# A change to a kernel

A Trainium2 kernel in Tile. Each change is traced through the code before it is run; then its result is given, and at the end why.

## The inputs

From the reference program:

~~~python
D_MODEL = 1024
BATCH = 1
SEQ = 256
DEPTH = 1
GRID_W = 64
CTX_LEN = 256
HEAD_DIM = 64
A_HEADS = 8
A_KV_HEADS = 2
A_GROUP = A_HEADS // A_KV_HEADS
WINDOW = 128
BLOCK = 128
A_SCALE = HEAD_DIM ** -0.5
MLA_HEADS = 8
MLA_NOPE = 64
MLA_ROPE = 32
MLA_V = 64
MLA_Q_LORA = 384
MLA_KV_LORA = 256
MLA_SCALE = (MLA_NOPE + MLA_ROPE) ** -0.5
A_Q_W = A_HEADS * HEAD_DIM
A_KV_W = A_KV_HEADS * HEAD_DIM
PROJ_SPLITS = (A_Q_W, A_Q_W + A_KV_W, A_Q_W + 2 * A_KV_W, A_Q_W + 2 * A_KV_W + MLA_Q_LORA,
               A_Q_W + 2 * A_KV_W + MLA_Q_LORA + MLA_KV_LORA)
PROJ_WIDTH = A_Q_W + 2 * A_KV_W + MLA_Q_LORA + MLA_KV_LORA + MLA_ROPE
MIX_WIDTH = A_HEADS * HEAD_DIM + MLA_HEADS * MLA_V
N_EXPERTS = 32
TOP_K = 4
D_FF = 1024
SWIGLU_LIMIT = 7.0
SWIGLU_ALPHA = 1.702
MOE_BLOCK = 256
ROPE_BASE = 10000.0
EPS = 1e-6
NEG_INF = -1e30
kernel_name = 'hybrid_swa_mla_moe_dit_layer'
_drawn_inputs = setup_inputs
def setup_inputs(seed: int = 0) -> dict:
    key = jax.random.key(seed)
    ks = jax.random.split(key, 24)
    f32 = jnp.float32
    L, D = DEPTH, D_MODEL
    def nrm(k, shape, scale):
        return jax.random.normal(k, shape, f32) * scale
    return {
        'x': nrm(ks[0], (BATCH, SEQ, D), 1.0),
        'c': nrm(ks[1], (BATCH, D), 1.0),
        'ctx': nrm(ks[2], (BATCH, CTX_LEN, D), 1.0),
        'c_ctx': nrm(ks[3], (D,), 1.0),
        'w_ada': nrm(ks[4], (L, D, 6 * D), 0.5 * D ** -0.5),
        'b_ada': nrm(ks[5], (L, 6 * D), 0.02),
        'g_mix_pre': 1.0 + nrm(ks[6], (L, D), 0.1),
        'g_mix_post': 1.0 + nrm(ks[7], (L, D), 0.1),
        'w_in': nrm(ks[8], (L, D, PROJ_WIDTH), D ** -0.5),
        'sink': nrm(ks[9], (L, A_HEADS), 1.0),
        'g_q_a': 1.0 + nrm(ks[10], (L, MLA_Q_LORA), 0.1),
        'w_uq': nrm(ks[11], (L, MLA_Q_LORA, MLA_HEADS * (MLA_NOPE + MLA_ROPE)), MLA_Q_LORA ** -0.5),
        'g_kv_a': 1.0 + nrm(ks[12], (L, MLA_KV_LORA), 0.1),
        'w_ukv': nrm(ks[13], (L, MLA_KV_LORA, MLA_HEADS * (MLA_NOPE + MLA_V)), MLA_KV_LORA ** -0.5),
        'w_o': nrm(ks[14], (L, MIX_WIDTH, D), MIX_WIDTH ** -0.5),
        'g_ffn_pre': 1.0 + nrm(ks[15], (L, D), 0.1),
        'g_ffn_post': 1.0 + nrm(ks[16], (L, D), 0.1),
        'w_router': nrm(ks[17], (L, D, N_EXPERTS), D ** -0.5),
        'b_router': nrm(ks[18], (L, N_EXPERTS), 0.01),
        'w_gate_up': nrm(ks[19], (L, N_EXPERTS, D, 2 * D_FF), D ** -0.5),
        'b_gate_up': nrm(ks[20], (L, N_EXPERTS, 2 * D_FF), 0.02),
        'w_down': nrm(ks[21], (L, N_EXPERTS, D_FF, D), D_FF ** -0.5),
        'b_down': nrm(ks[22], (L, N_EXPERTS, D), 0.02),
    }
def setup_inputs(seed=0):
    import zlib
    import numpy as np
    out = dict(_drawn_inputs(seed))
    spreads = {}
    factors = {'sink': 8.0, 'b_gate_up': 8.0, 'b_down': 8.0, 'g_q_a': 3.477, 'b_router': 4.927}
    for name, (base, spread) in spreads.items():
        noise = np.random.default_rng([zlib.crc32(name.encode()), seed]).standard_normal(out[name].shape)
        drawn = base * np.exp(spread * noise) if base else spread * noise
        out[name] = jnp.asarray(drawn.astype(out[name].dtype))
    for name, factor in factors.items():
        out[name] = (out[name] * factor).astype(out[name].dtype)
    return out
~~~

## The kernel

This version passes the check below. Parts that the changes do not touch are left out, as marked.

~~~python
from contextlib import ExitStack
import concourse.bass as bass
import concourse.tile as tile
from concourse import mybir
from concourse._compat import with_exitstack
F32 = mybir.dt.float32
F32R = mybir.dt.float32r
BF16 = mybir.dt.bfloat16
I32 = mybir.dt.int32
U32 = mybir.dt.uint32
AF = mybir.ActivationFunctionType
ALU = mybir.AluOpType
AX = mybir.AxisListType
PSUM = bass.MemoryType.PSUM
SP = mybir.EngineType.SP
P = 128
D = 1024
KD = D // P
T = 256
NT = T // P
E = 32
TOPK = 4
FF = 1024
CAP = 64
# ... lines 25 to 31 stand in the diff
LIMIT = 7.0
ALPHA = 1.702
A_SCALE = 64 ** -0.5
B_SCALE = 96 ** -0.5
NEG = -1e30
HEADS_A = [0, 4, 1, 5, 2, 6, 3, 7]
C_ID = 0
C_FOLD = C_ID + P
C_M0 = C_FOLD + CAP
C_M1 = C_M0 + P
C_TRI = C_M1 + P
C_IOTA = C_TRI + P
C_I96 = C_IOTA + P
C_E32 = C_I96 + 3 * E
C_THR = C_E32 + E
C_EV = C_THR + 1
C_ONE = C_EV + 1
C_END = C_ONE + P
R_CA, R_SA, R_CB, R_SB = 0, 64, 128, 160
R_SINK = 192
# ... lines 52 to 59 stand in the diff
W0, W1, W2, W3 = 16, 4, 16, 6
@with_exitstack
def layer_kernel(ctx, tc, x, cx, cc, wadr, bada, grows, win0, winB, winC, winD, wuqa, wuqb, wukv, wo, wr, wexp, bgu, bgx, bdn, cols, rows, consts, out):
    nc = tc.nc
    V, S, G, PE = nc.vector, nc.scalar, nc.gpsimd, nc.tensor
    cst = ctx.enter_context(tc.tile_pool(name="cst", bufs=1))
    ring = ctx.enter_context(tc.tile_pool(name="ring", bufs=R1))
    sm = ctx.enter_context(tc.tile_pool(name="sm", bufs=2))
    def slot():
        return ring.tile([P, 2048], F32, name="slot", tag="slot")
    def held(i):
        return cst.tile([P, 2048], F32, name="slot2", tag=f"held{i}")
    xt = [cst.tile([P, D], F32, name=f"xt{t}") for t in range(NT)]
    con = cst.tile([P, C_END], F32, name="con")
    col = cst.tile([P, G_END], F32, name="col")
    ccs = cst.tile([P, KD, 2], F32, name="ccs")
    posm = [cst.tile([P, E], F32, name=f"posm{t}") for t in range(NT)]
    wtok = [cst.tile([P, E], F32, name=f"wtok{t}") for t in range(NT)]
    vpost = cst.tile([P, D], F32, name="vpost")
    stM = ExitStack()
    stM.enter_context(tc.manual_schedule(engines={SP}))
    nc.sync.dma_start(ccs, cc)
    nc.sync.dma_start(con, consts)
    ident = con[:, C_ID:C_ID + P]
    fold = con[:, C_FOLD:C_FOLD + CAP]
    iota = con[:, C_IOTA:C_IOTA + P]
    mh = cst.tile([P, 8], F32, name="mh")
    G.memset(mh, -0.5)
    ident_b = cst.tile([P, P], BF16, name="ident_b")
    V.tensor_copy(ident_b, ident)
    tri_b = cst.tile([P, P], BF16, name="tri_b")
    V.tensor_copy(tri_b, con[:, C_TRI:C_TRI + P])
    ones_b = cst.tile([P, P], BF16, name="ones_b")
    V.memset(ones_b, 1.0)
    def rsqrt_mean(ss, n, r2=None):
        r = sm.tile([P, 1], F32, name="rstd", bufs=4)
        V.tensor_scalar(r, ss, 1.0 / n, EPS, op0=ALU.mult, op1=ALU.add)
        if r2 is None:
            r2 = sm.tile([P, 1], F32, name="rstd2", bufs=4)
        G.tensor_tensor(r2, r, mh[:, 0:1], op=ALU.pow)
        return r2
    flip = [0]
    def evac(o, i):
# ... lines 103 to 105 left out
        else:
            S.copy(o, i)
    def split(hi, lo, src, late=False, eng=V):
        a = S.copy(hi, src)
        b = eng.tensor_tensor(lo, src, hi.bitcast(F32), op=ALU.subtract)
# ... lines 111 to 113 left out
    def mm3(o, lhs, rhs, start, stop):
        lh, ll = lhs
        rh, rl = rhs
        PE.matmul(o, lh, rh, start=start, stop=False, skip_group_check=True)
        PE.matmul(o, lh, rl, start=False, stop=False, skip_group_check=True)
        PE.matmul(o, ll, rh, start=False, stop=stop, skip_group_check=True)
# ... lines 120 to 123 left out
    pqa = stA.enter_context(tc.tile_pool(name="pqa", bufs=1))
    stB = ExitStack()
    pq = stB.enter_context(tc.tile_pool(name="pq", bufs=1))
    stC = ExitStack()
    pc = stC.enter_context(tc.tile_pool(name="pc", bufs=1))
    stP = ExitStack()
    ps = stP.enter_context(tc.tile_pool(name="ps", bufs=1, space=PSUM))
    stQ = ExitStack()
    psb = stQ.enter_context(tc.tile_pool(name="psb", bufs=1, space=PSUM))
# ... lines 133 to 139 left out
    S.copy(onesr, con[:, C_ONE:C_ONE + P])
    mask_b = pqa.tile([P, 2 * P], BF16, name="mask_b")
    V.tensor_copy(mask_b, con[:, C_M0:C_M0 + 2 * P])
    row = pqa.tile([P, NT, R_END], F32, name="row")
# ... lines 144 to 149 left out
    ex = sm.tile([P, KD, 2], F32, name="ex", bufs=1)
    S.activation(ex, ccs, AF.Exp, scale=-1.0)
    V.tensor_scalar(ex, ex, 1.0, None, op0=ALU.add)
    V.reciprocal(ex, ex)
    silu = cst.tile([P, KD, 2], F32, name="silu")
    V.tensor_tensor(silu, ccs, ex, op=ALU.mult)
    silu4 = cst.tile([P, KD, 4], F32R, name="silu4")
    siluz = cst.tile([P, KD, 4], F32, name="siluz")
    V.memset(siluz, 0.0)
    V.tensor_copy(siluz[:, :, 0:2], silu)
    S.copy(silu4[:, :, 0:2], silu)
    V.tensor_tensor(silu4[:, :, 2:4], silu, silu4.bitcast(F32)[:, :, 0:2], op=ALU.subtract)
    mod = cst.tile([P, 2, KD, 2], F32, name="mod")
    st1 = ExitStack()
    p1 = st1.enter_context(tc.tile_pool(name="p1", bufs=1, side="right"))
    def load_ada(i):
        w = slot().rearrange("p (k c) -> p k c", c=D)
# ... lines 167 to 173 left out
    scr = slot().rearrange("p (j d) -> p j d", j=2)
    def norm_r(w, j, late=False):
        src = toks[w][j][0]
        ss = sm.tile([P, 1], F32, name="ss", bufs=4)
        a = S.activation(scr[:, j], src, AF.Square, accum_out=ss)
# ... lines 179 to 181 left out
    def norm_t(w, j, r):
        src = toks[w][j][0]
        xn = src if w == 0 else scr[:, j]
        V.tensor_scalar(xn, src, r, None, op0=ALU.mult)
        for g in range(2):
            p_ = ptp()
            for k in range(4):
                PE.transpose(p_[:, k], xn[:, (g * 4 + k) * P:(g * 4 + k + 1) * P], ident)
            S.copy(xraw[2 * w + g][:, :, j], p_)
    def fetch(src, n):
        w = slot()
        nc.sync.dma_start(w[:, 0:n], src)
        return w
    def units(tags):
        def load(src, n, use, late=False, eng=V, w=None):
            if w is None:
                w = fetch(src, n)
            m = n // len(use)
            r = []
            for i, q in enumerate(use):
                ei = eng[i] if isinstance(eng, tuple) else eng
                pool, bufs = tags[q]
                pr = pool.tile([P, 2, 1152], F32R, name="ws" + q, tag="ws" + q, bufs=bufs)
                pr = [pr[:, 0, 0:m], pr[:, 1, 0:m]]
                split(pr[0], pr[1], w[:, i * m:(i + 1) * m], late, ei)
                r.append(pr)
            return r
        return load
# ... lines 210 to 222 left out
    def ada_mm(ch, s, last):
# ... lines 224 to 231 left out
        for k in range(2):
            for q in range(2):
                for n in range(2):
                    PE.matmul(pad[ch][n], silu4[:, 2 * s + k], us[k][q][:, n * 512:(n + 1) * 512],
                              start=(s == 0 and k == 0 and q == 0), stop=(last and k == 1 and q == 1),
                              skip_group_check=True)
# ... lines 238 to 256 left out
    V.tensor_tensor(mod, pmt[:, :, :, 0:2], col[:, G_ADA:G_ADA + 16].rearrange("p (a k) -> p a k", a=2)[:, :, :, None]
                    .to_broadcast([P, 2, KD, 2]), op=ALU.add)
    V.tensor_tensor(mod, mod, pmt[:, :, :, 2:4], op=ALU.add)
    asc = cst.tile([P, KD, 2], F32, name="asc")
    V.scalar_tensor_tensor(asc, mod[:, 1], 1.0, col[:, G_MPRE:G_MPRE + 8][:, :, None].to_broadcast([P, KD, 2]),
                           op0=ALU.add, op1=ALU.mult)
    hTs = []
    def mod_x(w):
        which = toks[w][0][1]
        hi = cst.tile([P, KD, 2, P], F32R, name=f"hTh{w}", tag=f"big{w}")
        for k in range(KD):
            xf = xraw[2 * w + k // 4][:, k % 4]
            sc, bi = asc[:, k, which:which + 1], mod[:, 0, k, which:which + 1]
            V.tensor_scalar(xf, xf, sc, bi, op0=ALU.mult, op1=ALU.add)
            S.copy(hi[:, k], xf)
            (G if k % 4 == 3 else V).tensor_tensor(hTl[w][:, k], xf, hi.bitcast(F32)[:, k], op=ALU.subtract)
        hTs.append((hi, hTl[w]))
# ... lines 274 to 278 left out
    wB = kview(load1(winB[0], 1152, "a", True) + load1(winB[1], 1152, "b", True, G), 288)
# ... lines 280 to 284 left out
    kTg = [kv_[:, 0:512], kv_[:, 512:1024]]
    qTg = [x_.rearrange("p (t j c) -> p t j c", t=NT, c=P) for x_ in halves(1024, 2)]
    def proj(w, ws, n):
        p_ = [pmm((P, n)) for j in range(2)]
# ... lines 289 to 292 left out
    def rope(pool, o, i, cos, sin, h, nh):
        a = pool.tile([P, nh, 2, h], F32, name=f"ra{h}{nh}", tag=f"ra{h}", bufs=1)
        b = pool.tile([P, nh, 2, h], F32, name=f"rb{h}{nh}", tag=f"rb{h}", bufs=1)
        cb = cos.rearrange("p (a h) -> p a h", h=h)[:, None].to_broadcast([P, nh, 2, h])
        V.tensor_tensor(a, i, cb, op=ALU.mult)
        for j in range(2):
            sb = sin.rearrange("p (a h) -> p a h", h=h)[:, j][:, None].to_broadcast([P, nh, h])
            V.tensor_tensor(b[:, :, j], i[:, :, 1 - j], sb, op=ALU.mult)
        o = a if o is None else o
        V.tensor_tensor(o, a, b, op=ALU.add)
        return o
    def lowrank(p_, n, dst, sl, gcol):
        ss = sm.tile([P, 1], F32, name="ss", bufs=4)
        cn = pc.tile([P, 384], F32, name="cn")
        S.activation(cn[:, 0:n], p_, AF.Square, accum_out=ss)
        r = rsqrt_mean(ss, n)
        V.tensor_scalar(cn[:, 0:n], p_, r, None, op0=ALU.mult)
        m = n // P
        pt = ptp((P, m, P))
        for k in range(m):
            PE.transpose(pt[:, k], cn[:, k * P:(k + 1) * P], ident)
        for k in range(m):
            g = col[:, gcol + k:gcol + k + 1]
            if dst is cqT:
                S.activation(dst[:, sl, k], pt[:, k], AF.Copy, scale=g)
                continue
            S.activation(dst[0][:, sl, k], pt[:, k], AF.Copy, scale=g)
            V.scalar_tensor_tensor(dst[1][:, sl, k], pt[:, k], g, dst[0].bitcast(F32)[:, sl, k], op0=ALU.mult,
                                   op1=ALU.subtract)
    def stage_b(i, p_):
        t = i - 2
        pv = p_[:, 128:256].rearrange("p (h d) -> p h d", h=2)
        S.copy(vg[:, i], pv)
        kag = pc.tile([P, 2, 2, 32], F32, name="kag")
        kin = p_[:, 0:128].rearrange("p (h a d) -> p h a d", h=2, a=2)
        if t >= 0:
            rope(pc, kag, kin, row[:, t, R_CA:R_CA + 64], row[:, t, R_SA:R_SA + 64], 32, 2)
            rope(sm, krt[:, i].rearrange("p (h a d) -> p h a d", h=1, a=2),
# ... lines 331 to 336 left out
        PE.transpose(pt, kag.rearrange("p h a d -> p (h a d)"), ident)
        split(kTg[0][:, i * P:(i + 1) * P], kTg[1][:, i * P:(i + 1) * P], pt)
    def stage_a(t, p_):
# ... lines 340 to 343 left out
        for j in range(4):
            PE.transpose(pt[:, j], qf[:, j * P:(j + 1) * P], ident)
        split(qTg[0][:, t], qTg[1][:, t], pt)
    ones_f = con[:, C_ONE:C_ONE + P]
    ada_n = [0]
    ada_q = []
    def ada_load(pool=None):
        ch, s = divmod(ada_n[0], 4)
        ada_n[0] += 1
        if s == 0:
            G.memset(accs[ch], 0.0)
            nc.sync.dma_start(accs[ch][0:1], bada[ch:ch + 1])
        w = slot() if pool is None else pool.tile([P, 2048], F32, name="ax", tag="ax", bufs=1)
        w = w.rearrange("p (k c) -> p k c", c=D)
        nc.sync.dma_start(w, wadr[8 + ch * 4 + s].rearrange("p (k c) -> p k c", c=D))
        ada_q.append((ch, s, w))
    def ada_do(n=1):
        for _ in range(n):
            ch, s, w = ada_q.pop(0)
            a = accs[ch]
            for k in range(2):
                sk = silu[:, 2 * s + k, 0:1]
                if (ch, s, k) in ADA_G:
                    S.activation(w[:, k], w[:, k], AF.Copy, scale=sk)
                    G.tensor_tensor(a, a, w[:, k], op=ALU.add)
                else:
                    V.scalar_tensor_tensor(a, w[:, k], sk, a, op0=ALU.mult, op1=ALU.add)
# ... lines 371 to 375 left out
        for j, p_ in enumerate(proj(w, wC, 256)):
# ... lines 377 to 386 left out
        for j, p_ in enumerate(proj(w, wB, 288)):
# ... lines 388 to 392 left out
    pA = proj(1, wA, 512)
    ada_do()
    ada_load(p1)
    pD = proj(1, wD, 384)
    ada_do()
    for j in range(2):
        stage_a(j, pA[j])
    for j in range(2):
        lowrank(pD[j], 384, cqT, j, G_QA)
    ws = kview(load1(None, 1024, "a", w=fkv), 512)
    def up(i, p_, ws):
        for k in range(2):
            mm3(p_, (ckvT[0][:, i, k], ckvT[1][:, i, k]), ws[k], k == 0, k == 1)
        return p_
    pk = [up(i, prow() if i < 2 else pmm(), ws) for i in range(4)]
    st1.close()
    stC.close()
    st2 = ExitStack()
    p2 = ctx.enter_context(tc.tile_pool(name="p2", bufs=1, side="right", reuse_waits="tile"))
    kTm = [[cst.tile([P, 4, 4 * P], F32R, name=f"kTm{i}", tag=f"big{i}") for i in range(2)],
           [p2.tile([P, 4, 4 * P], F32R, name=f"kTl{i}", tag=f"k{i}") for i in range(2)]]
    qTm = [p2.tile([P, 2, NT, 4, P], F32R, name=f"qTm{i}", tag=f"q{i}") for i in range(2)]
    av = st2.enter_context(tc.tile_pool(name="av", bufs=1, side="right", reuse_waits="tile"))
# ... lines 416 to 423 stand in the diff
        S.copy(k96[:, :, 0:64], pk[i].rearrange("p (h d) -> p h d", h=8))
        for g in range(2):
            pt = ptp((96, 4, P))
            for j in range(4):
                PE.transpose(pt[:, j], k96[:, g * 4 + j], ident)
            ks = slice(i * P, (i + 1) * P)
            split(kTm[0][g][0:96, :, ks], kTm[1][g][0:96, :, ks], pt)
    wq = [fuq[0][:, 0:768], fuq[0][:, 768:1536], fuq[1][:, 0:768]]
    q96 = {}
    def q_up(n, t):
        if n == 0:
            q96[t] = pqa.tile([P, 8, 96], F32, name="q96", tag="ct", bufs=2)
        pq_ = prow((P, 4, 96))
        for k in range(3):
            PE.matmul(pq_, cqT[:, t, k], wq[k][:, n * 384:(n + 1) * 384], start=(k == 0), stop=(k == 2))
        S.copy(q96[t][:, n * 4:n * 4 + 4, 0:64], pq_[:, :, 0:64])
        rope(sm, q96[t][:, n * 4:n * 4 + 4, 64:96].rearrange("p h (a d) -> p h a d", a=2),
             pq_[:, :, 64:96].rearrange("p h (a d) -> p h a d", a=2), row[:, t, R_CB:R_CB + 32],
             row[:, t, R_SB:R_SB + 32], 16, 4)
        pt = ptp((96, 4, P))
        for j in range(4):
            PE.transpose(pt[:, j], q96[t][:, n * 4 + j], ident)
        split(qTm[n][0:96, 0, t], qTm[n][0:96, 1, t], pt)
    wv = []
    def v_split():
        r = slot().bitcast(F32R)
        split(r[:, 0:1024], r[:, 1024:2048], fuq[1][:, 768:1792])
        wv.extend([[r[:, k * 512:(k + 1) * 512], r[:, 1024 + k * 512:1536 + k * 512]] for k in range(2)])
    def v_up(i):
        pv = up(i, prow(), wv).rearrange("p (h d) -> p h d", h=8)
        S.copy(vm[:, i], pv)
    y = []
    def open_y():
        stQ.close()
        psy = stP.enter_context(tc.tile_pool(name="psy", bufs=1, space=PSUM, reuse_waits="tile"))
# ... lines 459 to 461 left out
    def load_wo(i):
        w = slot()
        nc.sync.dma_start(w, wo[i])
        for k in range(2):
            wov[2 * i + k] = w[:, k * 1024:(k + 1) * 1024]
    vmix = accs[0]
    rb = cst.tile([P, E], F32, name="rb")
    vcol = cst.tile([P, 2, KD], F32, name="vcol")
    wrb = accs[1][:, 0:KD * E].rearrange("p (k e) -> p k e", e=E)
    gs_ = {}
    def spread0(ch):
        gs_[ch] = slot()
        S.dma_start(gs_[ch][:, 0:D], bass.AP(tensor=grows.tensor, offset=grows.offset + (0 if ch == 0 else 1) * D,
                                             ap=[[0, P], [1, D]]))
    def spread1(ch):
        a, gs = accs[ch], gs_[ch]
        for n in range(2):
            sl = slice(n * 512, (n + 1) * 512)
            p_ = pmm((P, 512))
            PE.matmul(p_, ones_f, a[:, sl], start=True, stop=True)
            V.tensor_tensor(a[:, sl], p_, gs[:, sl], op=ALU.mult)
    def column(ch):
        p_ = pmm((P, KD))
        for k in range(KD):
            PE.matmul(p_[:, k:k + 1], accs[ch][:, k * P:(k + 1) * P], ones_f[:, 0:1], start=(k == 0), stop=(k == KD - 1),
                      skip_group_check=True)
        o = vcol[:, ch - 1]
        if ch == 1:
            V.tensor_copy(o, p_)
            V.tensor_tensor(wrb, wrs, o[:, :, None].to_broadcast([P, KD, E]), op=ALU.mult)
            p_ = pmm((P, E))
            for k in range(KD):
                PE.matmul(p_, ones_f, wrb[:, k], start=(k == 0), stop=(k == KD - 1))
            V.tensor_tensor(rb, p_, row[:, 0, R_BR:R_BR + E], op=ALU.add)
        else:
# ... lines 497 to 546 stand in the diff
                kt = 2 * g + kk
                ks = slice(kt * P, (kt + 1) * P)
                ops = []
                for h in range(2):
# ... lines 551 to 562 stand in the diff
                        PE.matmul(st[h][:, kk], *ops[h][i], start=(kk == 0 and i == 0), stop=(i == 3 and not (a and g)),
# ... lines 564 to 576 stand in the diff
        for kt in range(4):
# ... lines 578 to 592 stand in the diff
    def mix(k):
        for t in range(NT):
# ... lines 595 to 600 stand in the diff
                ada_load()
            if ada_q:
# ... lines 603 to 639 stand in the diff
        mix(u - 2)
        if u < 6:
            load_wo(u - 2)
# ... lines 643 to 650 stand in the diff
    if MANX:
        stM.close()
        stM.enter_context(tc.manual_schedule(engines={SP, *[getattr(mybir.EngineType, e_) for e_ in MANX]}))
    mix(KD - 1)
# ... lines 655 to 674 stand in the diff
    nx = stN.enter_context(tc.tile_pool(name="nx", bufs=2, reuse_waits="tile"))
    masks = []
    hs = [slice(n * 512, (n + 1) * 512) for n in range(2)]
    yv = [pqa.tile([P, D], F32, name="yv", tag="ct", bufs=2) for t in range(NT)]
    hT = [[nx.tile([P, 4, P], F32, name=f"h2T{n}") for n in range(2)] for t in range(NT)]
    sq = nx.tile([P, 512], F32, name="sq")
    r2 = [cst.tile([P, 1], F32, name=f"r2{t}") for t in range(NT)]
    wtr = [cst.tile([P, E], F32, name=f"wtr{t}") for t in range(NT)]
    def sums(src, n, o=None):
        s1 = sm.tile([P, 1], F32, name="ss", bufs=4)
        V.tensor_tensor(s1, src[:, 0:1], src[:, 1:2], op=ALU.add)
        return rsqrt_mean(s1, n, o)
    ssy = [sm.tile([P, 2], F32, name="ssy") for t in range(NT)]
    ssx = [sm.tile([P, 2], F32, name="ssx") for t in range(NT)]
    rs, pls = {}, {}
    trs = {}
    def ysq(t, n):
        S.activation(sq, y[t][n], AF.Square, accum_out=ssy[t][:, n:n + 1])
    def ymul(t, n):
        V.tensor_tensor(yv[t][:, hs[n]], y[t][n], vmix[:, hs[n]], op=ALU.mult)
    def xa(t, n):
        V.scalar_tensor_tensor(xt[t][:, hs[n]], yv[t][:, hs[n]], rs[t], xt[t][:, hs[n]], op0=ALU.mult, op1=ALU.add)
        S.activation(sq, xt[t][:, hs[n]], AF.Square, accum_out=ssx[t][:, n:n + 1])
    def xb(t, n):
        p_ = pmm((P, 4, P))
        for k in range(4):
            PE.transpose(p_[:, k], xt[t][:, (n * 4 + k) * P:(n * 4 + k + 1) * P], ident)
        S.copy(hT[t][n], p_)
# ... lines 703 to 708 left out
    def top(t):
        lg = sm.tile([P, E], F32, name="lg")
        V.scalar_tensor_tensor(lg, pls[t], r2[t], rb, op0=ALU.mult, op1=ALU.add)
        v8 = sm.tile([P, 8], F32, name="v8")
        V.max(v8, lg)
        i8 = sm.tile([P, 8], U32, name="i8")
        V.max_index(i8, v8, lg)
        f8 = sm.tile([P, TOPK], F32, name="f8")
        V.tensor_copy(f8, i8[:, 0:TOPK])
        eq = sm.tile([P, TOPK, E], F32, name="eq")
        V.tensor_tensor(eq, con[:, C_E32:C_E32 + E][:, None].to_broadcast([P, TOPK, E]),
                        f8[:, :, None].to_broadcast([P, TOPK, E]), op=ALU.is_equal)
        mk = sm.tile([P, E], BF16, name="mk")
        V.tensor_reduce(mk, eq.rearrange("p j e -> p e j"), axis=AX.X, op=ALU.max)
        masks.append(mk)
# ... lines 724 to 728 left out
        PE.matmul(pp, tri_b, masks[t], start=(t == 0), stop=True)
        tk["p", t] = pp
    def pos(t):
        pp = tk["p", t]
        V.scalar_tensor_tensor(posm[t], pp, 1.0, masks[t], op0=ALU.add, op1=ALU.mult)
        V.tensor_scalar(posm[t], posm[t], -1.0, None, op0=ALU.add)
    def weigh(t):
        v8, eq = tk[t]
        nv = sm.tile([P, 1], F32, name="nv")
        V.tensor_scalar(nv, v8[:, 0:1], -1.0, None, op0=ALU.mult)
        w4 = sm.tile([P, TOPK], F32, name="w4")
        sw = sm.tile([P, 1], F32, name="sw")
        S.activation(w4, v8[:, 0:TOPK], AF.Exp, bias=nv, accum_out=sw)
        V.reciprocal(sw, sw)
        V.tensor_scalar(w4, w4, sw, None, op0=ALU.mult)
        V.tensor_tensor(eq, eq, w4[:, :, None].to_broadcast([P, TOPK, E]), op=ALU.mult)
        V.tensor_reduce(wtok[t], eq.rearrange("p j e -> p e j"), axis=AX.X, op=ALU.add)
        ri = sm.tile([P, 1], F32, name="ri")
        V.reciprocal(ri, r2[t])
        V.tensor_scalar(wtr[t], wtok[t], ri, None, op0=ALU.mult)
# ... lines 749 to 752 left out
    oh0 = [sm.tile([P, 2, CAP], F32, name=f"oh{t}", bufs=1) for t in range(NT)]
    def hot(t):
        for i in range(2):
            V.tensor_scalar(oh0[t][:, i], iota[:, 0:CAP], posm[t][:, i:i + 1], r2[t], op0=ALU.is_equal, op1=ALU.mult)
    def warm(n):
        p_ = pmm((P, 2 * P))
        for i in range(n):
            PE.matmul(p_, ident_b, mask_b, start=True, stop=True)
    for f in XSEQ:
        eval(f)
    stN.close()
    stA.close()
    stP.close()
    mo = ctx.enter_context(tc.tile_pool(name="mo", bufs=2, reuse_waits="tile"))
    pacc = ctx.enter_context(tc.tile_pool(name="pacc", bufs=1, space=PSUM, reuse_waits="tile"))
    pm = ctx.enter_context(tc.tile_pool(name="pm", bufs=2, space=PSUM, reuse_waits="tile"))
    acc = [[pacc.tile([P, 512], F32, name=f"acc{t}{n}") for n in range(2)] for t in range(NT)]
    bg = mo.tile([P, E, 2, 4, 2], F32, name="bg", bufs=1)
    S.dma_start(bg, bgu)
    def px_tile():
        return pm.tile([P, 4, P], F32, name="px", tag="px", bufs=1)
    class Gather:
        def __init__(self, cols_, eng, oh=None):
            self.cols, self.eng, self.ne = cols_, eng, len(cols_)
            if oh is None:
                oh = [mo.tile([P, 2, CAP], F32, name="oh", tag=f"oh{t}") for t in range(NT)]
                for i, (pos_ap, w_ap) in enumerate(cols_):
                    for t in range(NT):
                        eng.tensor_scalar(oh[t][:, i], iota[:, 0:CAP], pos_ap(t), r2[t], op0=ALU.is_equal, op1=ALU.mult)
# ... lines 782 to 784 left out
        def pick(self, px, g):
            ne = self.ne
            for k in range(4):
                kk = g * 4 + k
                for t in range(NT):
                    PE.matmul(px[:, k, 0:ne * CAP], xt[t][:, kk * P:(kk + 1) * P],
                              self.oh[t][:, 0:ne].rearrange("p e c -> p (e c)"),
                              start=(k == 0 and t == 0), stop=(t == NT - 1), skip_group_check=True)
        def keep(self, px, g, spread=False):
            ne = self.ne
            for k in range(4):
                kk = g * 4 + k
                o, i = self.x[:, kk, 0:ne].rearrange("p e c -> p (e c)"), px[:, k, 0:ne * CAP]
                if spread and k % 2:
                    V.tensor_scalar(o, i, vcol[:, 1, kk:kk + 1], vcol[:, 0, kk:kk + 1], op0=ALU.mult, op1=ALU.add)
                else:
                    S.activation(o, i, AF.Identity, scale=vcol[:, 1, kk:kk + 1], bias=vcol[:, 0, kk:kk + 1])
# ... lines 802 to 805 left out
        def place(self, i):
            ctt = mo.tile([P, NT, P], F32, name="ctt", tag=f"ctt{i}")
            px = px_tile()
            for t in range(NT):
                wo_ = mo.tile([P, 2, CAP], F32, name="wo_", tag=f"wo{t}", bufs=1)
                self.eng.tensor_scalar(wo_, self.oh[t][:, i][:, None].to_broadcast([P, 2, CAP]),
                                       self.cols[i][1](t), None, op0=ALU.mult)
                PE.transpose(px[:, t], wo_.rearrange("p a c -> p (a c)"), ident)
            S.copy(ctt, px[:, 0:NT])
            self.ctt.append(ctt)
    def gemm(pt, wk, lhs, ks, after=None):
        for k in ks:
            for h in range(2):
                PE.matmul(pt[HALF[h]], lhs(k), wk(k, h), start=(k == 0), stop=(k == KD - 1), skip_group_check=True)
    def pw_tile():
        return pm.tile([P, 512], F32, name="pw", tag="pw", bufs=2)
    def evict(pt, name):
        y = mo.tile([P, 512], F32, name=name, tag="gy", bufs=GYB)
        S.copy(y, pt)
        return y
    def flip_z(gu):
        pf = pm.tile([P, 4, 2, CAP], F32, name="pf", tag="pf", bufs=1)
        for b in range(4):
            PE.transpose(pf[:, b].rearrange("p h c -> p (h c)"), gu[:, b * P:(b + 1) * P], ident)
        return pf
    def swiglu(pf, bias, actT, c):
# ... lines 832 to 834 left out
        V.tensor_scalar(zg, zg, LIMIT, None, op0=ALU.min)
        sg = mo.tile([P, 4, CAP], F32, name="sg")
        S.activation(sg, zg, AF.Sigmoid, scale=ALPHA)
        V.tensor_scalar(zl, zl, LIMIT, -LIMIT, op0=ALU.min, op1=ALU.max)
        V.tensor_tensor(sg, zg, sg, op=ALU.mult)
# ... lines 840 to 849 left out
    def pre(p, eng=G, oh=None):
        es = (2 * p, 2 * p + 1)
# ... lines 852 to 874 left out
    NL = 3 * E
    flag = cst.tile([P, 1], F32, name="flag")
    cnt = cst.tile([1, 1], I32, name="cnt")
    def count():
        mk3 = []
        for t in range(NT):
            mk3.append(mo.tile([P, 3, E], BF16, name="mk3", tag="z"))
# ... lines 882 to 888 left out
        PE.matmul(px[0:1, 1:2], flag[0:NL], con[0:NL, C_ONE:C_ONE + 1], start=True, stop=True,
                  skip_group_check=True)
# ... lines 891 to 915 left out
    def loads(n):
        for q in order[:n]:
            if q not in slots:
                load(q[0], (q[1],))
# ... lines 920 to 960 left out
    def finish():
        ssy = [sm.tile([P, 2], F32, name="ssy") for t in range(NT)]
        f = [slot() for t in range(NT)]
        for t in range(NT):
            for n in range(2):
                S.activation(f[t][:, D + n * 512:D + n * 512 + 512], acc[t][n], AF.Square, accum_out=ssy[t][:, n:n + 1])
                V.tensor_tensor(f[t][:, hs[n]], acc[t][n], vpost[:, hs[n]], op=ALU.mult)
        for t in range(NT):
            r = sums(ssy[t], D)
            for n in range(2):
                V.scalar_tensor_tensor(f[t][:, hs[n]], f[t][:, hs[n]], r, xt[t][:, hs[n]], op0=ALU.mult, op1=ALU.add)
                nc.sync.dma_start(out[0, t * P:(t + 1) * P, hs[n]], f[t][:, hs[n]])
    finish()
    stM.close()
    n_over = nc.values_load(cnt[0:1, 0:1], min_val=0, max_val=NL)
    with tc.If(n_over > 0):
        ov = slot()
        px = px_tile().rearrange("p k c -> p (k c)")
        PE.matmul(px[0:NL, 0:1], con[0:NL, C_TRI:C_TRI + NL], flag[0:NL], start=True, stop=True)
        sel = ov[:, 0:NL]
        before = ov[:, NL:NL + 1]
        V.tensor_copy(before[0:NL], px[0:NL, 0:1])
        V.tensor_scalar(sel[0:NL], con[0:NL, C_I96:C_I96 + NL], before[0:NL], flag[0:NL], op0=ALU.is_equal, op1=ALU.mult)
        px = px_tile().rearrange("p k c -> p (k c)")
        PE.matmul(px[0:1, 0:NL], con[0:NL, C_EV:C_EV + 1], sel[0:NL], start=True, stop=True)
# ... lines 986 to 988 left out
        for t in range(NT):
            pair = []
            for i, src in enumerate((posm[t], wtr[t])):
                rep = ov[:, 256:256 + NL].rearrange("p (a e) -> p a e", e=E)
                V.tensor_copy(rep, src[:, None].to_broadcast([P, 3, E]))
                px = px_tile().rearrange("p k c -> p (k c)")
                PE.transpose(px[0:NL, 0:P], rep.rearrange("p a e -> p (a e)"), ident)
# ... lines 996 to 1001 left out
                PE.matmul(px[:, 0:NL], tr[0:NL], sel[0:NL], start=True, stop=True)
                tab = ov[:, 512 + (2 * t + i) * NL:512 + (2 * t + i + 1) * NL]
                V.tensor_copy(tab, px[:, 0:NL])
                pair.append(tab)
            tabs.append(pair)
        with tc.For_i(0, n_over, 1) as i:
            ei = nc.values_load(lst[0:1, bass.ds(i, 1)], engines=[SP], min_val=0, max_val=E - 1)
            bt = ov[:, 896:912].rearrange("p (c b h) -> p c b h", c=2, b=4)
            nc.sync.dma_start(bt, bgx[bass.ds(ei, 1)].rearrange("o p c b h -> p (o c) b h"))
            def dyn(s0):
                ws_ = {}
                def wk(k, h):
                    j = s0 + k // 2
                    if j not in ws_:
                        ws_[j] = slot()
                        nc.sync.dma_start(ws_[j], wexp[bass.ds(ei * SLOTS + j, 1)].rearrange("o p c -> p (o c)"))
# ... lines 1018 to 1033 left out
def _layout(i):
    import numpy as np
    g = {k: np.asarray(v) for k, v in i.items()}
    f = np.float32
    w = {}
    w["x"] = g["x"].reshape(NT, P, D)
    w["cx"] = g["ctx"].reshape(NT, P, D)
    w["cc"] = np.stack([g["c"].reshape(KD, P), g["c_ctx"].reshape(KD, P)], -1).transpose(1, 0, 2)
    wa = g["w_ada"].reshape(KD, P, 6 * D)
    w["wadr"] = wa.reshape(4, 2, P, 6, D).transpose(3, 0, 2, 1, 4).reshape(24, P, 2048)
    w["bada"] = g["b_ada"].reshape(6, D)[2:6]
    w["grows"] = np.concatenate([g[n].reshape(1, D) for n in ("g_mix_post", "g_ffn_post")])
    win = g["w_in"].reshape(KD, P, -1)
    qa = win[:, :, 0:512].reshape(KD, P, 8, 64)[:, :, HEADS_A].reshape(2, 4, P, 512)
    w["win0"] = qa.transpose(0, 2, 1, 3).reshape(2, P, 2048)
    kb = np.concatenate([win[:, :, 512:768], win[:, :, 1408:1440]], 2).reshape(2, 4, P, 288)
    w["winB"] = kb.transpose(0, 2, 1, 3).reshape(2, P, 1152)
    w["winC"] = win[:, :, 1152:1408].transpose(1, 0, 2).reshape(P, 2048)
    w["winD"] = win[:, :, 768:1152].reshape(2, 4, P, 384).transpose(0, 2, 1, 3).reshape(2, P, 1536)
    uq = g["w_uq"].reshape(3, P, 768)
    w["wuqa"] = uq[0:2].transpose(1, 0, 2).reshape(P, 1536)
    kv = g["w_ukv"].reshape(256, 8, 2, 64).transpose(0, 2, 1, 3).reshape(2, P, 1024)
    kv = kv.reshape(2, P, 2, 512).transpose(1, 2, 0, 3).reshape(P, 2048)
    w["wukv"] = kv[:, 0:1024]
    w["wuqb"] = np.concatenate([uq[2], kv[:, 1024:2048]], 1)
    o_ = g["w_o"].reshape(16, 64, D)[HEADS_A + list(range(8, 16))]
    w["wo"] = o_.reshape(4, 2, P, D).transpose(0, 2, 1, 3).reshape(4, P, 2048)
    w["wr"] = g["w_router"].reshape(KD, P, E).transpose(1, 0, 2)
    wexp = np.empty((E, SLOTS, P, 2, 2, 512), f)
    gu = g["w_gate_up"].reshape(E, 4, 2, P, 2, 2, 512)
    wexp[:, 0:8].reshape(E, 2, 4, P, 2, 2, 512)[...] = gu.transpose(0, 5, 1, 3, 2, 4, 6)
    dn = g["w_down"].reshape(E, 4, 2, P, 2, 512)
    wexp[:, 8:12][...] = dn.transpose(0, 1, 3, 2, 4, 5)
    w["wexp"] = wexp.reshape(E * SLOTS, P, 2048)
    b = g["b_gate_up"].reshape(E, 2, 2, 4, P).transpose(0, 4, 2, 3, 1)
# ... lines 1069 to 1077 stand in the diff
        inv = f(10000.0) ** (-np.arange(q, dtype=f) / f(q))
        ang = np.concatenate([(pos // 64).astype(f)[:, None] * inv, (pos % 64).astype(f)[:, None] * inv], 1)
        c, s = np.cos(ang).astype(f), np.sin(ang).astype(f)
        return [c, c, -s, s]
    rows = np.concatenate(table(64) + table(32)
                          + [np.broadcast_to(g["sink"].reshape(1, 8), (T, 8)),
                             np.broadcast_to(g["b_router"].reshape(1, E), (T, E))], 1)
    w["rows"] = rows.reshape(NT, P, R_END).transpose(1, 0, 2)
    con = np.zeros((P, C_END), f)
    r = np.arange(P)
    con[:, C_ID:C_ID + P] = np.eye(P)
    con[:, C_FOLD:C_FOLD + CAP] = (r[:, None] % CAP == np.arange(CAP)[None])
    con[:, C_M0:C_M0 + P] = np.where(r[None] <= r[:, None], 0.0, NEG)
    con[:, C_M1:C_M1 + P] = np.where(r[None] >= r[:, None], 0.0, NEG)
    con[:, C_TRI:C_TRI + P] = r[:, None] < r[None]
    con[:, C_IOTA:C_IOTA + P] = r[None] % CAP
    con[:, C_I96:C_I96 + 3 * E] = np.arange(3 * E)[None]
    con[:, C_E32:C_E32 + E] = np.arange(E)[None]
    con[:, C_THR] = (r // E + 1) * CAP
    con[:, C_EV] = r % E
    con[:, C_ONE:C_ONE + P] = 1.0
    w["consts"] = con
    return {k: np.ascontiguousarray(v, f) for k, v in w.items()}
_TC = {"schedule_with_timeline_sim": True}
_ORDER = ["x", "cx", "cc", "wadr", "bada", "grows", "win0", "winB", "winC", "winD", "wuqa", "wuqb", "wukv", "wo", "wr", "wexp", "bgu", "bgx", "bdn", "cols",
          "rows", "consts"]
def kernel(**inputs):
# ... lines 1105 to 1109 left out
    for n in _ORDER:
        arrays[f"in_{n}"] = w[n]
        args.append(nc.dram_tensor(f"in_{n}", w[n].shape, F32, kind="ExternalInput").ap())
    args.append(nc.dram_tensor("out_0", (1, T, D), F32, kind="ExternalOutput").ap())
# ... lines 1114 to 1117 left out
~~~

## The check

Each version is built for the chip and then run in the instruction-level simulator with its race detector on. The run must end, and the outputs must be finite and agree with the reference within bounds. A version can fail by a data race, a semaphore race, a deadlock, NaN or inf, wrong values, a read of memory that it has not written, or a refusal by the build. The simulator fills memory that was never written with NaN and refuses most reads of bytes that still belong to an earlier tile. Tile gives a tile its slot at its first write; tiles of one tag take their slots in the order in which the code first writes them, while other ready work may be reordered; a deadlock over slots is found when the kernel is built.

## Change 1, to the kernel above

~~~diff
--- before.py
+++ after.py
@@ -25,7 +25,7 @@
 SLOTS = 12
 R1 = 5
 R2 = 4
-RSEQ = ("r", "r", "d0", "d1", "r", "r", "d2", "k0", "q0", "b0", "k1", "q1", "b1", "r", "x", "x", "x", "x")
+RSEQ = ("d0", "d1", "d2", "r", "r", "r", "k0", "q0", "b0", "k1", "q1", "b1", "r", "r", "x", "x", "x", "x")
 ADA_G = {(c, s, k) for c in (1, 2) for s in range(4) for k in range(1)}
 ADA_N = {0, 4, 2, 3, 7}
 EPS = 1e-6
@@ -52,8 +52,8 @@
 R_BR = 200
 R_END = 232
 G_ADA, G_MPRE, G_QA, G_KVA, G_FPRE, G_SINK = 0, 48, 56, 59, 61, 69
-G_END = 70
-OFB = 4
+G_END = 71
+OFB = 3
 GYB = 3
 MANX = ('PE', 'DVE', 'Activation', 'Pool')
 XSEQ = ("ysq(0,0)", "ymul(0,0)", "ysq(0,1)", "norm1(0)", "ymul(0,1)", "ysq(1,0)", "ymul(1,0)", "ysq(1,1)", "warm(W0)", "xa(0,0)", "xb(0,0)", "norm1(1)", "ymul(1,1)", "xa(0,1)", "warm(W1)", "xb(0,1)", "logit(0,0)", "xa(1,0)", "norm2(0)", "xb(1,0)", "logit(0,1)", "xa(1,1)", "warm(W1)", "xb(1,1)", "logit(1,0)", "logit(1,1)", "top(0)", "norm2(1)", "place(0)", "warm(W2)", "top(1)", "place(1)", "warm(W3)", "pos(0)", "hot(0)", "pos(1)", "hot(1)")
@@ -416,8 +416,13 @@
     vm = av.tile([P, 4, 8, 64], F32, name="vm")
     nsink = sm.tile([P, 8], F32, name="nsink", bufs=1)
     V.tensor_scalar(nsink, row[:, 0, R_SINK:R_SINK + 8], -1.0 / A_SCALE, None, op0=ALU.mult)
-    sel = av.tile([8, 8, P], F32R, name="sel")
-    S.copy(sel, ident[0:8, 0:8][:, :, None].to_broadcast([8, 8, P]))
+    sel = av.tile([P, 4, P], F32R, name="sel")
+    for h in range(2):
+        hp = slice(64 * h, 64 * h + 64)
+        S.copy(sel[hp], ident[hp, 64 * h:64 * h + 4][:, :, None].to_broadcast([64, 4, P]))
+    mxs = {g: av.tile([P, NT, P], F32, name=f"mx{g}") for g in ("a", 0, 1)}
+    for g in mxs:
+        G.memset(mxs[g], 0.0)
     def k_up(i):
         k96 = pqa.tile([P, 8, 96], F32, name="k96", tag="ct", bufs=2)
         S.copy(k96[:, :, 64:96], krt[:, i][:, None].to_broadcast([P, 8, 32]))
@@ -497,50 +502,48 @@
             V.scalar_tensor_tensor(o, p_, 1.0, col[:, G_FPRE:G_FPRE + KD], op0=ALU.add, op1=ALU.mult)
             V.tensor_tensor(wrs, wrs, o[:, :, None].to_broadcast([P, KD, E]), op=ALU.mult)
     HALF = [slice(0, CAP), slice(CAP, P)]
-    mxs = {}
     rows_ = {}
     ess = {}
     def top_a(j):
-        if j == 0:
-            mxs["a"] = sm.tile([P, NT, 8], F32, name="mxa", bufs=1)
         for t in range(NT):
             s_ = [pmm((P, 512)) for h in range(2)]
-            for h in range(2):
-                PE.matmul(s_[h], qTg[0][HALF[h], t, j], kTg[0][HALF[h]], start=True, stop=False, skip_group_check=True)
             kb = 3 - t
             for h in range(2):
-                PE.matmul(s_[h][:, kb * P:(kb + 1) * P], ident_b, mask_b[:, t * P:(t + 1) * P], start=False, stop=True,
+                PE.matmul(s_[h][:, kb * P:(kb + 1) * P], ident_b, mask_b[:, t * P:(t + 1) * P], start=True, stop=False,
                           skip_group_check=True)
             for h in range(2):
-                V.tensor_reduce(mxs["a"][:, t, 4 * h + j:4 * h + j + 1], s_[h], axis=AX.X, op=ALU.max)
+                PE.matmul(s_[h], qTg[0][HALF[h], t, j], kTg[0][HALF[h]], start=False, stop=True, skip_group_check=True)
+            for h in range(2):
+                V.tensor_reduce(mxs["a"][:, t, 64 * h + j:64 * h + j + 1], s_[h], axis=AX.X, op=ALU.max)
     def top_b(h):
         n, j = divmod(h, 4)
-        if j == 0:
-            mxs[n] = sm.tile([P, NT, 4], F32, name=f"mxb{n}", bufs=1)
         for t in range(NT):
             s_ = pmm((P, 512))
             PE.matmul(s_, qTm[n][0:96, 0, t, j], kTm[0][n][0:96, j], start=True, stop=True)
             V.tensor_reduce(mxs[n][:, t, j:j + 1], s_, axis=AX.X, op=ALU.max)
     def shift(g):
-        m, n = mxs[g], 8 if g == "a" else 4
+        m = mxs[g]
         if g == "a":
-            V.scalar_tensor_tensor(m, m, -1.0, nsink[:, None].to_broadcast([P, NT, 8]), op0=ALU.mult, op1=ALU.min)
+            m4 = m.rearrange("p t (h c) -> p t h c", h=2)[:, :, :, 0:4]
+            V.scalar_tensor_tensor(m4, m4, -1.0, nsink.rearrange("p (h j) -> p h j", h=2)[:, None].to_broadcast([P, NT, 2, 4]),
+                                   op0=ALU.mult, op1=ALU.min)
         else:
-            V.tensor_scalar(m, m, -1.0, None, op0=ALU.mult)
+            V.tensor_scalar(m[:, :, 0:4], m[:, :, 0:4], -1.0, None, op0=ALU.mult)
         p_ = pmm((P, T))
         for t in range(NT):
-            PE.transpose(p_[0:n, t * P:(t + 1) * P], m[:, t], ident)
-        r = rows_[g] = av.tile([8, T], F32R, name="nmax", tag="nmax", bufs=2)
-        S.copy(r[0:n], p_[0:n])
+            PE.transpose(p_[:, t * P:(t + 1) * P], m[:, t], ident)
+        r = rows_[g] = av.tile([P, T], F32R, name="nmax", tag="nmax", bufs=2)
+        S.copy(r, p_)
         if g == "a":
-            ess[g] = av.tile([8, T], F32, name="es", bufs=1)
-            S.activation(ess[g], r.bitcast(F32), AF.Exp, scale=A_SCALE, bias=col[0:8, G_SINK:G_SINK + 1])
+            for h in range(2):
+                ess[h] = av.tile([P, T], F32, name=f"es{h}")
+                S.activation(ess[h], r.bitcast(F32), AF.Exp, scale=A_SCALE, bias=col[:, G_SINK + h:G_SINK + h + 1])
     pT_ = {}
     pa_ = {}
     def weights(u):
         a = u < 4
         pT_[u] = [av.tile([P, 4, T], F32, name="pT", bufs=4) for h in range(2)]
-        pa_[u] = [av.tile([P, 2, T], F32, name="pa", bufs=2) for h in range(2)]
+        pa_[u] = [av.tile([P, 2, T], F32, name="pa", bufs=3) for h in range(2)]
         for g in range(2):
             st = [pmm((P, 2, T)) for h in range(2)]
             for kk in range(2):
@@ -551,12 +554,12 @@
                     if a:
                         k_ = [x_[HALF[h], ks] for x_ in kTg]
                         q_ = [x_[HALF[h], :, u] for x_ in qTg]
-                        sl, r = sel[:, 4 * h + u], rows_["a"]
+                        sl, r = sel[HALF[h], u], rows_["a"][HALF[h]]
                     else:
                         n, j = divmod(2 * (u - 4) + h, 4)
                         k_ = [x_[n][0:96, j, ks] for x_ in kTm]
                         q_ = [qTm[n][0:96, i, :, j] for i in range(2)]
-                        sl, r = sel[0:4, j], rows_[n][0:4]
+                        sl, r = sel[0:96, j], rows_[n][0:96]
                     ops.append([(k_[0], q_[0]), (k_[0], q_[1]), (k_[1], q_[0]), (sl, r)])
                 for i in range(4):
                     for h in range(2):
@@ -564,13 +567,17 @@
                                   skip_group_check=True)
                 if a and g:
                     t = 3 - kt
-                    for h in range(2):
-                        PE.matmul(st[h][:, kk, t * P:(t + 1) * P], mask_b[:, t * P:(t + 1) * P], ident_b, start=False,
-                                  stop=True, skip_group_check=True)
+                    for c in range(2):
+                        cs = HALF[c]
+                        for h in range(2):
+                            PE.matmul(st[h][:, kk, t * P + c * 64:t * P + c * 64 + 64], mask_b[cs, t * P:(t + 1) * P],
+                                      ident_b[cs, cs], start=False, stop=True, skip_group_check=True)
             for h in range(2):
                 S.activation(pT_[u][h][:, 2 * g:2 * g + 2], st[h], AF.Exp, scale=A_SCALE if a else B_SCALE)
         for h in range(2):
-            G.tensor_tensor(pa_[u][h], pT_[u][h][:, 0:2], pT_[u][h][:, 2:4], op=ALU.add)
+            eng, pa = (V if h else G), pa_[u][h]
+            eng.tensor_tensor(pa, pT_[u][h][:, 0:2], pT_[u][h][:, 2:4], op=ALU.add)
+            eng.tensor_tensor(pa[:, 0], pa[:, 0], pa[:, 1], op=ALU.add)
     def values(u):
         pT, pa = pT_.pop(u), pa_.pop(u)
         po = pmm((P, 2, T))
@@ -578,15 +585,13 @@
             for h in range(2):
                 vs = vg[:, kt, h] if u < 4 else vm[:, kt, 2 * (u - 4) + h]
                 PE.matmul(po[HALF[h], 0], vs, pT[h][:, kt], start=(kt == 0), stop=(kt == 3), skip_group_check=True)
-        for i in range(2):
-            for h in range(2):
-                PE.matmul(po[HALF[h], 1], ones_f[:, 0:64], pa[h][:, i], start=False, stop=(i == 1 and u >= 4),
-                          skip_group_check=True)
+        for h in range(2):
+            PE.matmul(po[HALF[h], 1], ones_f[:, 0:64], pa[h][:, 0], start=False, stop=(u >= 4), skip_group_check=True)
         if u < 4:
             for h in range(2):
-                PE.matmul(po[HALF[h], 1], sel.bitcast(F32)[:, 4 * h + u, 0:64], ess["a"], start=False, stop=True,
+                PE.matmul(po[HALF[h], 1], sel.bitcast(F32)[:, u, 0:64], ess[h], start=False, stop=True,
                           skip_group_check=True)
-        rz = av.tile([P, T], F32, name="rz", bufs=2)
+        rz = av.tile([P, T], F32, name="rz", bufs=1)
         V.reciprocal(rz, po[:, 1])
         oT[u] = av.tile([P, T], F32, name="of", bufs=OFB)
         V.tensor_tensor(oT[u], po[:, 0], rz, op=ALU.mult)
@@ -595,6 +600,20 @@
             for n in range(2):
                 PE.matmul(y[t][n], oT[k][:, t * P:(t + 1) * P], wov[k][:, n * 512:(n + 1) * 512],
                           start=(k == 0), stop=(k == KD - 1), skip_group_check=True)
+    rings2 = []
+    slots = {}
+    tag = {"b0": "big0", "b1": "big1", "d0": "held0", "d1": "held1", "d2": "held2"}
+    def load(e, js):
+        for j in js:
+            q = RSEQ[len(slots) % len(RSEQ)]
+            if q == "r":
+                w = slot()
+            elif q == "x":
+                w = rings2[0].tile([P, 2048], F32, name="slot2", tag="slot2")
+            else:
+                w = (cst if q in tag else p2).tile([P, 2048], F32, name="slot2", tag=tag.get(q, q))
+            slots[e, j] = w
+            nc.sync.dma_start(w, wexp[e * SLOTS + j])
     def ada(n):
         for _ in range(n):
             if ada_n[0] < 16:
@@ -603,37 +622,50 @@
                 ada_do()
     ada_load()
     ada_load()
-    for i in range(4):
-        top_a(i)
-        k_up(i)
-        ada(1)
+    stM.close()
+    stM.enter_context(tc.manual_schedule(engines={SP, mybir.EngineType.PE}))
+    k_up(0)
+    top_a(0)
+    k_up(1)
+    top_a(1)
+    ada(1)
+    k_up(2)
+    k_up(3)
+    top_a(2)
+    top_a(3)
+    v_split()
+    ada(2)
+    for t in range(NT):
+        q_up(0, t)
+    for i in range(2):
+        v_up(i)
     shift("a")
-    for n in range(2):
-        for t in range(NT):
-            q_up(n, t)
-        if n == 0:
-            v_split()
-            ada(1)
-    for i in range(4):
+    for t in range(NT):
+        q_up(1, t)
+    for i in range(2, 4):
         v_up(i)
     open_y()
-    spread0(0)
+    ada(1)
     load_wo(0)
     for j in range(4):
         weights(j)
+        if j:
+            values(j - 1)
         top_b(2 * j)
         top_b(2 * j + 1)
+        if j > 1:
+            mix(j - 2)
         if j % 2:
             shift(j // 2)
-        if j:
-            values(j - 1)
-        if j > 1:
-            mix(j - 2)
         if j == 0:
+            load_wo(1)
+            spread0(0)
+        if j == 1:
+            column(1)
             spread1(0)
-            load_wo(1)
-            column(1)
         ada(2)
+        if j == 3:
+            load(0, range(0, 3))
     for u in range(4, 8):
         weights(u)
         values(u - 1)
@@ -643,8 +675,10 @@
         if u == 4:
             column(2)
             ada(2)
+        if u == 5:
+            load(0, range(3, 6))
+        if u == 6:
             spread0(3)
-        if u == 6:
             spread1(3)
     values(7)
     mix(6)
@@ -655,20 +689,8 @@
     st2.close()
     stB.close()
     ring2 = ctx.enter_context(tc.tile_pool(name="ring2", bufs=R2, side="right", reuse_waits="tile"))
-    slots = {}
-    tag = {"b0": "big0", "b1": "big1", "d0": "held0", "d1": "held1", "d2": "held2"}
-    def load(e, js):
-        for j in js:
-            q = RSEQ[len(slots) % len(RSEQ)]
-            if q == "r":
-                w = slot()
-            elif q == "x":
-                w = ring2.tile([P, 2048], F32, name="slot2", tag="slot2")
-            else:
-                w = (cst if q in tag else p2).tile([P, 2048], F32, name="slot2", tag=tag.get(q, q))
-            slots[e, j] = w
-            nc.sync.dma_start(w, wexp[e * SLOTS + j])
-    load(0, range(0, 8))
+    rings2.append(ring2)
+    load(0, range(6, 8))
     load(1, range(0, 4))
     load(0, range(8, 12))
     stN = ExitStack()
@@ -1069,9 +1091,11 @@
     w["bgu"] = b.transpose(1, 0, 2, 3, 4)
     w["bgx"] = b
     w["bdn"] = g["b_down"].reshape(E, D)
+    sk = np.full((P, 2), NEG, f)
+    sk[0:4, 0], sk[64:68, 1] = g["sink"].reshape(2, 4)
     w["cols"] = np.concatenate(
         [g[n].reshape(-1, P).T for n in ("b_ada", "g_mix_pre", "g_q_a", "g_kv_a", "g_ffn_pre")]
-        + [np.tile(g["sink"].reshape(8, 1), (P // 8, 1))], 1)
+        + [sk], 1)
     pos = np.arange(T)
     def table(dim):
         q = dim // 4
~~~

### Trace

1. Hunks in order.
- RSEQ: expert slots now start d0, d1, d2, r, r, r.
- `G_END` 71 (second sink column), `OFB` 3.
- `sel` becomes [128,4,128] F32R; `mxs` three [128,2,128] tiles in `av`, zeroed by GpSimd.
- `top_a`: mask matmul first with `start=True`; maxima at columns 64h+j.
- `top_b`, `shift`: full 128-wide transposes; `nmax` [128,256]; `es0`, `es1`.
- `weights`: `pa` bufs 3; shift operands `sel[HALF[h], u]`, `sel[0:96, j]`; mask matmul split into K=64 halves; extra `pa` add.
- `values`: one ones matmul; sink matmul K=128; `rz` bufs 1.
- `load` defined earlier; schedule reordered, PE made manual; early loads 0–5.
- `rings2.append`, `load(0, range(6, 8))`; host `sk` columns.

2. `sel`. For h=0, `sel[p,j,:]` = ident[p,j]; for h=1, ident[p,64+j]. So plane j holds ones on partitions j and 64+j. Both halves are written by `S.copy` as F32R before use, starting at partitions 0 and 64.

3. `top_a`. The mask matmul writes columns kb*128.. (384 for t=0, 256 for t=1) with `start=True`, clearing the bits of that whole bank. The score matmul with `start=False` then overwrites where bits are clear and adds on the mask block. All 512 columns get written, and each `s_[h]` is its own 2 KiB bank. The two score matmuls use row tiles 0 and 64 but separate tiles, so no bank is shared.

4. `shift("a")`. `m4` selects columns 0:4 and 64:68; `nsink` index 4h+j matches head h*4+j under `HEADS_A`. The other columns are 0 from the memset. After transposition `r` rows j and 64+j carry the shifts and the rest are zero, all 128 partitions written. `sel[HALF[h], u]` against `rows_["a"][HALF[h]]` picks row 64h+u, with both operands starting on the same partition.

5. MLA shift. `sel[0:96, j]` has ones at j and 64+j. Does row 64+j add a wrong term? `top_b` writes only `mxs[n][:, t, j:j+1]`, j<4, so column 64+j stays 0 and adds nothing.

6. Sink. `ess[0]` = exp(scale·r + col 69): rows 0:4 get the sink, all others bias −1e30 and give 0. `ess[1]` is the same with rows 64:68. `sel[:, u, 0:64]` sums rows u and 64+u, of which one is zero, leaving the right head. `sk[0:4,0], sk[64:68,1]` unpack `reshape(2,4)`, and 48+8+3+2+8+2 = 71 = `G_END`.

7. Denominator. `pa[:,0]` now holds all four key tiles. kt=0 `start=True` clears the bank on the quadrants of `HALF[h]`, so `po[HALF[h],1]` is overwritten by the ones matmul and the sink adds after it.

8. Split mask matmul. With a and g=1, kk=0 gives kt=2, t=1; kk=1 gives kt=3, t=0. `st[h]` is [128,2,256] fp32, 2 KiB, one bank. The arithmetic holds: `mask_b[cs, block].T @ ident_b[cs, cs]` gives out[key, 64c+n] = mask[64c+n, key]. The PE order is c0h0, c0h1, c1h0, c1h1. c=0 reads partitions 0:64 (row tile 0), c=1 reads 64:128 (row tile 64). All four write 128 partitions.

9. Is a bank shared between row tiles? `st[0]` gets c0h0 (tile 0) at columns 384:448 for kk=0, then two instructions later c1h0 (tile 64) at 448:512. `st[1]` is written by the i=3 shift matmul from tile 64, then c0h1 from tile 0 one instruction apart, then c1h1 from tile 64. The Trainium skill (TensorE: Matmul & The Clock Gate) says matmuls start and end in order but those in distinct row groups run concurrently. The Trainium skill (PSUM — Partial Sum Buffer) says different row tiles may not access one bank at once, software must synchronise them, and disjoint columns do not help. Tile gives two TensorE instructions queue order only. No printed line waits between these matmuls. The old form was one K=128 matmul over the whole array per head. The conflict first arises in `weights(0)`, g=1, and repeats for u=1..3.

10. Slot counts in `av`. `pT` bufs 4: `weights(j)` holds two while `values(j-1)` frees two, and the code keeps that order. `pa` bufs 3: `weights(1)` takes the third slot for h=0 on GpSimd; h=1 on DVE needs `pa_[0][0]` released by the ones matmul in `values(0)`. That matmul needs only the `weights(0)` adds and a `pmm` tile. PE's `weights(1)` matmuls do not need the waiting DVE add, which sits ahead of `V.reciprocal(rz, ...)` without any PE instruction before it needing that reciprocal. No cycle appears.

11. `of` bufs 3. At j=3 `values(2)` writes oT[2] with oT[1] live (oT[0] freed by `mix(0)` at j=2): two live. At u=4 `values(3)` then `mix(2)`: again two or three. `nmax` bufs 2: "a" and 0 live; `shift(1)` at j=3 comes after `weights(3)`, the last matmul reader of "a".

12. Ring of five. The `ada` count: 2 preloads, `ada(1)`, `ada(2)`, `ada(1)` reach 6 loads and 4 done; four `ada(2)` reach 14 and 12; `ada(2)` at u=4 reaches 16 and 14. The old sequence: 2 + 4 + 1 + 8 + 2 = 17 capped at 16, done 15. Chunk 3 needs all 16 done before `spread1(3)` at u=6; lines 643–650 are only partly printed, so any further `ada` call there is not visible. `column(1)` at j=1 follows 6+... done = 4+2 = 6 only.

13. Correction needed on `column(1)`. Chunk 1 is complete at 8 done. Calls before the j loop: `ada(1)`, `ada(2)`, `ada(1)` give 4 done; j=0 gives 6. In the old code `column(1)` at j=0 followed 5 calls, and `spread1(0)` needs 4. A passing kernel with `column(1)` after 5 implies earlier `ada_do` calls: the printed `ada_do()` pairs around `pA`, `pD` and lines 371–392 supply them. The new count at `column(1)` is 6 against 5, at `column(2)` 12 against 13. The offset is at least 3, so 12+3 ≥ 12 closes it, and chunk 3 completes by u=4.

14. Early loads. `load(0, range(0,3))` writes tags held0–2, some of whose earlier users are in omitted lines. `load(0, range(3,6))` at u=5 takes three ring slots kept until the MoE phase; wo3, loaded at u=5, is live until `mix(7)`, wo2 frees at `mix(5)`, and `spread0(3)` takes that slot: five at most. No "x" tag occurs before `rings2.append` (indices 14–17). The net `av` growth of 2 KiB cannot be totalled, since some tiles of the other pools are left out.

15. Weighing. Values, shapes and slot counts close. The split mask matmul puts unsynchronised writes from row tiles 0 and 64 into one PSUM bank on every run, since PE order is fixed. A space refusal or a cycle on held tags would come earlier but is not shown. The forecast is a PSUM bank conflict in `weights(0)`.

Verdict before the run: it fails with a data race (chance of passing: 27 in 100).

### Result

The version failed with a data race.

~~~text
PsumBankConflict: PSUM bank conflict (core 0): PE WRITE(mm_1298) and the earlier PE WRITE(mm_1298) both use PSUM bank 2, partitions 0-31, and nothing orders them: the earlier instruction is PE instruction #588 and engine PE is only synchronized with PE instructions through #548. PSUM collision: two Tensor Engine matmuls from different row tiles (stationary operands at SBUF partitions 64 and 0, tiling mode 64x128) write the same PSUM bank quadrant (partitions 0-127 and 0-127) without ordering. The PE array runs different row tiles of one tiling mode concurrently; on trn2 this is NRT error 1004 (PSUM_COLLISION) at 4 or more fp32 columns per matmul and silently wrong sums at 1-2 columns.
Prior Instruction I-1306 :  PE Matmult out=[dt.float32@mm_1298_set:[[512, 128], [1, 256]]] in=[dt.float32r@nmax_1200_set+16384:[[256, 64], [1, 256]], dt.float32r@sel_970_set+32768:[[512, 64], [1, 128]]] start_tensor_calc=False stop_tensor_calc=False tile_size=(64, 128) tile_position=(64, 0) 
Current Instruction I-1308 :  PE Matmult out=[dt.float32@mm_1298_set+128:[[512, 128], [1, 64]]] in=[dt.bfloat16@ident_b_80_set:[[128, 64], [1, 64]], dt.bfloat16@mask_b_103_set+128:[[256, 64], [1, 128]]] start_tensor_calc=False stop_tensor_calc=True tile_size=(64, 128) tile_position=(0, 0) ldweights=False 
~~~

## Trying a fix

Step 9 found this fault. `I-1306` is the i=3 shift matmul of `st[1]`, row tile 64. `I-1308` is the mask matmul c=0, h=1, row tile 0, at column 128 of the same bank `mm_1298`. One K=128 mask matmul per head removes these mixed 64-row tiles.

~~~diff
--- before.py
+++ after.py
@@ -568,9 +568,7 @@
                 if a and g:
                     t = 3 - kt
-                    for c in range(2):
-                        cs = HALF[c]
-                        for h in range(2):
-                            PE.matmul(st[h][:, kk, t * P + c * 64:t * P + c * 64 + 64], mask_b[cs, t * P:(t + 1) * P],
-                                      ident_b[cs, cs], start=False, stop=True, skip_group_check=True)
+                    for h in range(2):
+                        PE.matmul(st[h][:, kk, t * P:(t + 1) * P], mask_b[:, t * P:(t + 1) * P], ident_b, start=False,
+                                  stop=True, skip_group_check=True)
             for h in range(2):
                 S.activation(pT_[u][h][:, 2 * g:2 * g + 2], st[h], AF.Exp, scale=A_SCALE if a else B_SCALE)
~~~

The remaining 64-row matmuls into `st[h]` all use the row tile of head h, and the K=128 mask form passed in the kernel before the change. The mask values and columns stay the same, and no tile is added. `spread0(3)` at u=6 may wait for the ring slot that `mix(5)` frees at u=7, while `spread1(3)` holds `pmm` banks, but a deadlock over slots is found when the kernel is built, and the failing version reached the simulator. A pass is likelier. Chance of passing: 73 in 100.

The patched version passed the check.

The pass confirms that with one K=128 mask matmul per head the check finds no unordered bank writes; the patched version was not run on a chip. The patch cures the fault and gives up one part of the change, the 64-row mask pieces. The ring wait of `spread0(3)` ended in no deadlock.

## Why change 1 failed

The rule is in both the message and the Trainium skill (PSUM — Partial Sum Buffer): different row tiles of one tiling mode must not write the same bank quadrant without synchronisation. In the split mask matmul the row tile follows c, while the bank `st[h]` follows h. Before the change the mask matmul had K=128, outside the 64x128 mode, and every 64-row matmul into `st[h]` came from row tile 64h.

A chip would be harmed: at 64 fp32 columns the skill gives error 1004 (not run on a chip).

The trace in hindsight. Step 9 decided it and named the reported pair. Step 9 is false in "columns 384:448 for kk=0" and "448:512": with kk=0, t=1 the columns are 128:192 and 192:256. Its other pairs (c0h0 against c1h0, c0h1 against c1h1) are the same fault and are absent from the patched version. The run reached the simulator, so the doubts of steps 14 and 15 about space and a cycle on the held tags are settled. Step 12 is also false in "lines 643–650 are only partly printed": the diff shows all eight of them, and their only `ada` call is the `ada(2)` at u=4. The totals in step 12, such as "done 15" and "6 only", are false as they stand: they leave out the `ada_do()` calls printed beside `pA` and `pD`, as step 13 notes. Steps 12–14 otherwise rested on left-out lines; the offset of 3 in step 13 was inferred.

To carry over. When a K=128 matmul is split into K=64 pieces, list for each PSUM bank the SBUF start partition of the operands of every matmul that writes it, neighbouring matmuls included. Two row tiles of one tiling mode must not write the same bank quadrant without a wait or an explicit drain.
